# A change to a kernel

A Trainium2 kernel in raw Bass. Each change is traced through the code before it is run; then its result is given, and at the end why.

## The inputs

From the reference program:

~~~python
D_MODEL = 1024
BATCH = 1
SEQ = 256
DEPTH = 2
EPS = 1e-6
GLA_HEADS = 4
GLA_DK = 128
GLA_DV = 256
GLA_GATE_RANK = 16
GLA_GATE_TAU = 16.0
GLA_CHUNK = 64
GLA_PROJ = GLA_HEADS * (2 * GLA_DK + 2 * GLA_DV) + GLA_GATE_RANK
SWA_HEADS = 16
SWA_KV_HEADS = 4
SWA_GROUP = SWA_HEADS // SWA_KV_HEADS
SWA_HEAD_DIM = 64
SWA_WINDOW = 128
SWA_BLOCK = 128
ROT_DIM = SWA_HEAD_DIM // 4
ROPE_THETA = 500000.0
PEER_HEADS = 8
PEER_N_KEYS = 128
PEER_EXPERTS = PEER_N_KEYS * PEER_N_KEYS
PEER_TOPK = 16
PEER_QDIM = 256
PEER_BLOCK = 128
CHUNK = 64
Q_BLOCK = 128
D_FF = 4 * D_MODEL
A_HEADS = 4
A_DQK = 128
A_DV = D_MODEL // A_HEADS
B_HEADS = 8
B_NOPE = 128
B_ROPE = 64
B_VDIM = D_MODEL // B_HEADS
B_QLORA = 384
B_KVLORA = 256
ROPE_THETA_2 = 10000.0
N_A = DEPTH // 2
N_B = DEPTH - N_A
A_PROJ = A_HEADS * (2 * A_DQK + A_DV) + D_MODEL + 2 * A_HEADS
_drawn_inputs = setup_inputs
def setup_inputs(seed=0):
    out = dict(first_inputs(seed))
    for name, value in second_inputs(seed + 1).items():
        if name != "x":
            out[name + "_2"] = value
    return out
def setup_inputs(seed=0):
    import zlib
    import numpy as np
    out = dict(_drawn_inputs(seed))
    spreads = {}
    factors = {'norm_g': 3.314,
     'gla_b_g2': 4.359,
     'gla_norm_g': 7.062,
     'kv_mod_b': 6.407,
     'kv_norm_g': 8.0,
     'swa_sinks': 8.0,
     'mod_b_2': 2.682,
     'norm_g_2': 3.094,
     'a_head_norm_2': 8.0,
     'b_q_norm_2': 8.0,
     'kv_mod_b_2': 8.0,
     'kv_norm_2': 8.0,
     'kv_lora_norm_2': 8.0}
    for name, (base, spread) in spreads.items():
        noise = np.random.default_rng([zlib.crc32(name.encode()), seed]).standard_normal(out[name].shape)
        drawn = base * np.exp(spread * noise) if base else spread * noise
        out[name] = __import__('jax').numpy.asarray(drawn.astype(out[name].dtype))
    for name, factor in factors.items():
        out[name] = (out[name] * factor).astype(out[name].dtype)
    return out
~~~

## The kernel

This version passes the check below. Parts that the changes do not touch are left out, as marked.

~~~python
from contextlib import ExitStack
import numpy as np
import concourse.bass as bass
from concourse import mybir
from concourse.alu_op_type import AluOpType as ALU
ACT = mybir.ActivationFunctionType
AX = mybir.AxisListType.X
F32 = mybir.dt.float32
I32 = mybir.dt.int32
U32 = mybir.dt.uint32
F32R = mybir.dt.float32r
FP16 = mybir.dt.float16
# ... lines 13 to 15 left out
SEQ = 256
# ... lines 17 to 26 left out
SWA_H, SWA_KV, SWA_D = 16, 4, 64
# ... lines 28 to 43 left out
N_SLABS = 0
MLP_ROOM = 8192
for _name, _n in PLAN:
    START[_name] = N_SLABS
    N_SLABS += _n
SPLIT = ["gla_qk", "gla_v", "gla_og", "gla_out", "kv", "swa_q", "swa_out", "ml_qk", "ml_v", "ml_o", "ml_out", "mla_out", "peer_q0", "u0", "v0", "peer_q1", "u1", "v1", "ffn1_0", "ffn2_0", "ffn1_1", "ffn2_1"]
PLAIN = []
for _name, _n in PLAN:
    for _ in range(_n):
        PLAIN.append((PLAIN[-1] if PLAIN else 0) + (_name not in SPLIT))
TILES = 128
TILE0 = {}
_at = 0
for _name, _n in PLAN:
    if _name in SPLIT:
        TILE0[_name] = _at
        _at += 2 * _n
STRIPS = 28
FIRST_STRIPS = 7
LOOP_STRIPS = 4
MOD1 = [0, 6]
KVMOD1 = 12
MOD2 = [14, 20]
KVMOD2 = 26
SH1, SC1, G1, SH2, SC2, G2 = range(6)
V_STRIPS = [[7, 8, 12, 13], [14, 15, 16, 17]]
SIDE_STRIPS = {"swa": [9, 10, 11], "ml": [18, 19, 21], "ff_0": [20, 26, 27, 22], "mla": [23, 24, 25]}
ORDER = (list(range(FIRST_STRIPS)) + V_STRIPS[0] + SIDE_STRIPS["swa"] + V_STRIPS[1] + SIDE_STRIPS["ml"]
         + SIDE_STRIPS["ff_0"] + SIDE_STRIPS["mla"])
assert sorted(ORDER) == list(range(STRIPS))
PLACE = [ORDER.index(n) for n in range(STRIPS)]
V_FIRST = [PLACE[V_STRIPS[l][0]] for l in range(2)]
SIDE = sum(SIDE_STRIPS.values(), [])
COLS = {}
N_COLS = 0
for _name, _n in [("mod_b", STRIPS * 8), ("norm1", 32), ("kvn1", 8), ("fin", 8),
                  ("norm2", 64), ("kvn2", 8), ("b_g2", 4), ("qn", 3), ("kvl", 2), ("pos", 4)]:
    COLS[_name] = N_COLS
    N_COLS += _n
COLS_POS = COLS["pos"]
N_COLS -= 4
ROWS = {}
N_ROWS = 0
for _name, _n in [("sinks", 16), ("gates_b", 8), ("inv", ROT1 + ROT2), ("gla_norm", DV), ("head_norm", D)]:
    ROWS[_name] = N_ROWS
    N_ROWS += _n
N_ROWS_KEPT = ROWS["gla_norm"]
POOL_SLABS, HEAD_START = 6, 23.0
EXP_AT = [5, 8, 14, 20, 44]
TURN_AT, ROUTES_FROM = 46, 48
PAIRED_FROM = 16
PAIRED = 64 - PAIRED_FROM
CLEARS = 8
FIRST_CLEARS = [START["gla_v"], START["gla_og"], START["gla_out"]]
TWO_PI = 6.283185307179586
TWO_PI_A = 6.28125
TWO_PI_B = float(np.float32(round((TWO_PI - TWO_PI_A) * 2**21) / 2**21))
TWO_PI_C = float(np.float32(TWO_PI - TWO_PI_A - TWO_PI_B))
def build(nc, io, marks):
    new_marks = {}
    with ExitStack() as ctx:
        def sb(name, shape, dt=F32):
            return ctx.enter_context(nc.sbuf_tensor(name, shape, dt))
        def sem(name):
            return ctx.enter_context(nc.semaphore(name))
        with ExitStack() as scope:
            scope.enter_context(nc.sbuf_tensor("mlp_room", [P, MLP_ROOM], F32))
            mlp_hi, mlp_lo = (scope.enter_context(nc.sbuf_tensor(n, [P, DC, SEQ], F32R)) for n in ("mlp_hi", "mlp_lo"))
            hid_hi, hid_lo = (scope.enter_context(nc.sbuf_tensor(n, [P, FF // P, SEQ], F32R)) for n in ("hid_hi", "hid_lo"))
        def over_gate(name, at_):
            with ExitStack() as scope:
                scope.enter_context(nc.sbuf_tensor(f"{name}_room", [P, at_], F32))
                return scope.enter_context(nc.sbuf_tensor(name, [P, DC, SEQ], F32R))
        Y_AT, LAYER_AT, GLA_Y_AT, SWA_OWN_AT, SWA_KV_AT, ML_AT, MLA_Y_AT, GLA_LO_AT = 4096, 6144, 15392, 14336, 26816, 19696, 10880, 29088
        yT_lo = over_gate("yT_lo", Y_AT)
        gla_y, swa_y, ml_y, mla_y = (over_gate(n, at_) for n, at_ in (("gla_y", GLA_Y_AT), ("swa_y", LAYER_AT),
                                                                      ("ml_y", LAYER_AT), ("mla_y", MLA_Y_AT)))
        kv_hi, kv_lo, own_hi = (over_gate(n, at_) for n, at_ in (("kv_hi", SWA_KV_AT), ("kv_lo", LAYER_AT),
                                                                 ("own_hi", SWA_OWN_AT)))
        ml_hi, ml_lo = (over_gate(n, at_) for n, at_ in (("ml_hi", ML_AT), ("ml_lo", ML_AT + DC * SEQ)))
        gla_hi, gla_lo = over_gate("gla_hi", Y_AT), over_gate("gla_lo", GLA_LO_AT)
        gate = sb("gate", [P, KEYS * SEQ])
        ring = sb("ring", [P, RING, SLAB])
        small = sb("small", [P, 4224])
        cols = sb("cols", [P, N_COLS])
        rows = sb("rows", [P, N_ROWS_KEPT])
        subk = sb("subk", [P, 2, 2, KEYS])
        w_gates = sb("w_gates", [P, DC, 8])
        modc = sb("modc", [P, STRIPS, 8])
        strip_part = sb("strip_part", [P, 8])
        scale_c = sb("scale_c", [P, 8])
        scale_c2 = sb("scale_c2", [P, 8])
        ident = sb("ident", [P, P])
        ones = sb("ones", [P, P])
        zeros = sb("zeros", [P, P])
        iota = sb("iota", [P, P])
        token = sb("token", [P, 1])
        band = sb("band", [P, 2 * P])
        after = sb("after", [P, 2 * P])
        blockm = sb("blockm", [P, 2 * P])
        upper = sb("upper", [P, P])
        trig = sb("trig", [P, 2, NT, ROT1 + ROT2])
        stat = sb("stat", [P, 64])
        eps = sb("eps", [P, 1])
        ps = ctx.enter_context(nc.psum_tensor("ps", [P, 8, BANK], F32))
        pos_i = sb("pos_i", [P, 4], I32)
        q_i = sb("q_i", [P, NT * 40], I32)
        u_part = sb("u_part", [P, 2, SEQ])
        split_hi = sb("split_hi", [P, 2, D], F32R)
        split_lo = sb("split_lo", [P, 2, D], F32R)
        with ExitStack() as scope:
            hT = scope.enter_context(nc.sbuf_tensor("hT", [P, DC, SEQ], F32))
            x = scope.enter_context(nc.sbuf_tensor("x", [P, NT, D], F32))
        with ExitStack() as scope:
            h_parts = scope.enter_context(nc.sbuf_tensor("h_parts", [P, 2, DC, SEQ], F32R))
        hT_lo, hT_hi = h_parts[:, 0, :, :], h_parts[:, 1, :, :]
        gate_hi = sb("gate_hi", [P, 2, SEQ], F32R)
        gate_lo = sb("gate_lo", [P, 2, SEQ], F32R)
        c_loop = sb("c_loop", [P, D])[:, :]
        mod_w = sb("mod_w", [P, 2, D])
        class Area:
            def __init__(self, buf, at=0):
                self.buf, self.at = buf, at
            def take(self, *shape):
                n = int(np.prod(shape))
                ap = self.buf[:, self.at:self.at + n]
                self.at += n
                if len(shape) == 2:
                    return ap.rearrange("p (a b) -> p a b", a=shape[0])
                if len(shape) == 3:
                    return ap.rearrange("p (a b c) -> p a b c", a=shape[0], b=shape[1])
                if len(shape) == 4:
                    return ap.rearrange("p (a b c d) -> p a b c d", a=shape[0], b=shape[1], c=shape[2])
                return ap
        def bc(ap, *shape):
            return ap.to_broadcast([P, *shape])
        common = Area(gate)
        xn = common.take(NT, D)
        row = common.take(D)
        diag = common.take(8, P)
        yT = common.take(DC, SEQ)
        LAYER = common.at
        assert (LAYER, LAYER - DC * SEQ) == (LAYER_AT, Y_AT)
        fin_row = yT.rearrange("p a b -> p (a b)")[:, 0:D]
        kept = gate[:, LAYER:LAYER + NT * D].rearrange("p (a b) -> p a b", a=NT)
        vector_steps, scalar_steps, tensor_steps, gpsimd_steps = (
            sem("vector_steps"), sem("scalar_steps"), sem("tensor_steps"), sem("gpsimd_steps"))
        slab_landed = [[sem(f"slab_landed{j}_{e}") for e in range(2)] for j in range(RING)]
        slab_used = sem("slab_used")
        hi_made, lo_made = sem("hi_made"), sem("lo_made")
        gate_lo_made = sem("gate_lo_made")
        hi_free, lo_free = sem("hi_free"), sem("lo_free")
        x_kept, x_back = sem("x_kept"), sem("x_back")
        sems = {"V": vector_steps, "A": scalar_steps, "T": tensor_steps, "G": gpsimd_steps, "S": slab_used, "L": lo_free}
        cols_landed, inputs_landed = sem("cols_landed"), sem("inputs_landed")
        c_landed, x_landed, c_kept = sem("c_landed"), sem("x_landed"), sem("c_kept")
        c_row_landed, c_loop_landed = sem("c_row_landed"), sem("c_loop_landed")
        gla_in_landed = sem("gla_inputs_landed")
        head_norm_landed = sem("head_norm_landed")
        scale_landed, shift_landed, first_mod_landed = (
            [sem(f"{q}_landed{k}") for k in range(DC)] for q in ("first_scale", "first_shift", "first_mod"))
        first_mod_used = sem("first_mod_used")
        mod_landed = [sem("mod_landed0"), sem("mod_landed1")]
        mod_used = sem("mod_used")
# ... lines 208 to 228 left out
            def wait_ge(self, semaphore, value):
                if self.seen.get(id(semaphore), 0) < value:
                    self.seen[id(semaphore)] = value
                    self.eng.wait_ge(semaphore, value)
# ... lines 233 to 261 left out
        def first_loads_sync(sp):
# ... lines 263 to 266 left out
            for c in range(DC):
# ... lines 268 to 270 left out
                sp.dma_start(shift_mod[:, c, :], io["mod"][PLACE[MOD1[0] + SH1] * DC + c]).then_inc(shift_landed[c], 16)
        GLA_INPUTS = 2 * 16
        def scale_loads(eng, first, last):
            for c in range(first, last):
                eng.dma_start(first_mod[:, c, :], io["mod"][PLACE[MOD1[0] + SC1] * DC + c]).then_inc(scale_landed[c], 16)
# ... lines 276 to 296 left out
        def scale_chunk_vector(v, c):
            v.eng.wait_ge(scale_landed[c], 16)
            s = PLACE[MOD1[0] + SC1]
            chunk_product(first_mod[:, c, :], mod_b(s, c), modc[:, s, c:c + 1]).then_inc(first_mod_used, 1)
        def shift_chunk_vector(v, c):
            v.eng.wait_ge(shift_landed[c], 16)
            s = PLACE[MOD1[0] + SH1]
# ... lines 304 to 347 left out
        def side_chunks_vector(v, stage, first, last):
            for q in range(first, last):
                s, k = SIDE_STRIPS[stage][q // DC], q % DC
                n = SIDE.index(s) * DC + k
                v.eng.wait_ge(c_row_landed, 16 * (1 if stage == "swa" else 2))
# ... lines 353 to 389 left out
        def stats_scalar(a, name, after, src=None, n=D, parts=NT):
# ... lines 391 to 429 left out
        def first_scale_vector(v):
            v.wait_ge(*when("c_act"))
            scale, shift = PLACE[MOD1[0] + SC1], PLACE[MOD1[0] + SH1]
# ... lines 433 to 440 left out
            for c in range(DC):
# ... lines 442 to 445 left out
                nc.vector.scalar_tensor_tensor(out=scale_c[:, c:c + 1], in0=modc[:, scale, c:c + 1], scalar=1.0,
                                               in1=col("norm1", 0)[:, c:c + 1], op0=ALU.add, op1=ALU.mult) \
                    .then_inc(vector_steps, v.step(f"n1.scale{c}"))
        def first_turned_scalar(a):
            shift = PLACE[MOD1[0] + SH1]
            for c in range(DC):
                a.wait_ge(*when(f"n1.scale{c}"))
                a.wait_ge(*when(f"n1.turned{c // 2}"))
                nc.scalar.activation(hT[:, c, :], ps[:, c // 2, (c % 2) * SEQ:(c % 2 + 1) * SEQ], ACT.Identity,
                                     scale=scale_c[:, c:c + 1], bias=modc[:, shift, c:c + 1]) \
                    .then_inc(scalar_steps, a.step(f"n1.T{c}"))
                if c % 2:
                    a.wait_ge(*when(f"n1.T{c}"))
                    nc.scalar.activation(gla_hi[:, c - 1:c + 1, :].rearrange("p a b -> p (a b)"),
                                         hT[:, c - 1:c + 1, :].rearrange("p a b -> p (a b)"), ACT.Copy) \
# ... lines 461 to 679 left out
        def less_vector(v, name, tmp, lo, hi, b, bank, sc, sh, mark):
            v.wait_ge(*when(f"{name}.turned{b}"))
            v.wait_ge(*when(f"{mark}.hi{2 * b + 1}"))
            for c in (2 * b, 2 * b + 1):
                nc.vector.scalar_tensor_tensor(
                    out=tmp[:, c, :], in0=ps[:, bank + b, (c % 2) * SEQ:(c % 2 + 1) * SEQ], scalar=sc[:, c:c + 1],
                    in1=hi[:, c, :].bitcast(F32), op0=ALU.mult, op1=ALU.subtract) \
                    .then_inc(vector_steps, v.step(f"{mark}.less{c}"))
            for c in (2 * b, 2 * b + 1):
                v.wait_ge(*when(f"{mark}.less{c}"))
                nc.vector.tensor_scalar(lo[:, c, :], tmp[:, c, :], modc[:, PLACE[sh], c:c + 1], None, ALU.add) \
                    .then_inc(vector_steps, v.step(f"{mark}.lo{c}"))
# ... lines 692 to 751 left out
            else:
                ins = nc.vector.scalar_tensor_tensor(out=x[:, i, half(nb)], in0=xn[:, i, half(nb)], scalar=rstd,
                                                     in1=old, op0=ALU.mult, op1=ALU.add)
            ins.then_inc(vector_steps, v.step(f"{name}.x{i}{nb}"))
        def tile_residual_vector(v, name, norm, s, bank=0, returned=0):
            def part(i, nb):
                gated_vector(v, name, i, nb, bank, lambda nb, i: f"{name}.full{2 * nb + i}", False)
                added_vector(v, name, i, nb, returned)
            part(0, 0)
            part(0, 1)
            part(1, 0)
            part(1, 1)
            tile_rstd_vector(v, norm, s, 0)
        def tile_post_vector(v, name, norm, bank):
            def z(i, nb):
                gated_vector(v, name, i, nb, bank, lambda nb, i: f"{name}.ss{i}{nb}", True)
            z(0, 0)
            z(0, 1)
            tile_part_vector(v, name, 0, 0)
            tile_rstd_vector(v, name, 0, 0)
            for nb in range(2):
                added_vector(v, name, 0, nb, rstd=stat_col(0, "rstd", 0))
            tile_part_vector(v, name, 0, 1)
            z(1, 0)
            z(1, 1)
            tile_rstd_vector(v, name, 0, 1)
            added_vector(v, name, 1, 0, rstd=stat_col(0, "rstd", 1))
            added_vector(v, name, 1, 1, rstd=stat_col(0, "rstd", 1))
            if norm:
                tile_rstd_vector(v, norm, 1, 0)
        def tile_post_scalar(a, name, bank):
            spare = diag.rearrange("p a b -> p (a b)")
            for i in range(NT):
                for nb in range(2):
                    a.wait_ge(*when(f"{name}.full{2 * nb + i}"))
                    square_scalar(a, name, 0, i, nb, spare[:, half(nb)], ps[:, bank + 2 * nb + i, :])
                tile_std_scalar(a, name, 0, i, False)
        def tile_norm_vector(v, name, s=1):
            nc.vector.tensor_scalar(xn[:, 0, :], x[:, 0, :], stat_col(s, "rstd", 0), None, ALU.mult) \
                .then_inc(vector_steps, v.step(f"{name}.xn0"))
            tile_part_vector(v, name, s, 1)
            tile_rstd_vector(v, name, s, 1)
            nc.vector.tensor_scalar(xn[:, 1, half(0)], x[:, 1, half(0)], stat_col(s, "rstd", 1), None, ALU.mult) \
                .then_inc(vector_steps, v.step(f"{name}.xn1a"))
        def scale_vector(v, name, dst, gain, sc):
            nc.vector.scalar_tensor_tensor(out=dst[:, :], in0=modc[:, PLACE[sc], :], scalar=1.0, in1=gain,
                                           op0=ALU.add, op1=ALU.mult).then_inc(vector_steps, v.step(f"{name}.scale"))
        KEEP_BUSY = {"n2_0": 14, "n1_1": 16, "n2_1": 13, "m1": 32, "m2_0": 22, "m1_1": 21, "m2_1": 21,
                     "swa.q": 13, "ml.h": 11, "pq0": 12,}
        def keep_busy_tensor(t, place, bank):
            for mark in free[bank]:
                t.wait_ge(*when(mark))
            for _ in range(KEEP_BUSY[place]):
                nc.tensor.matmul(ps[:, bank, 0:P], ident[:, :], ident[:, :], start=True, stop=True)
        def tile_turn_tensor(t, name, bank, read_by):
            keep_busy_tensor(t, name, bank)
            for i in range(NT):
                for c in range(DC):
                    b = bank + c // 2
                    if i == 0 and c % 2 == 0:
                        for mark in free[b]:
                            t.wait_ge(*when(mark))
                    t.wait_ge(*when(f"{name}.xn0" if i == 0 else f"{name}.xn1a" if c < DC // 2 else f"{name}.xn1b"))
                    ins = nc.tensor.transpose(ps[:, b, (c % 2) * SEQ + i * P:(c % 2) * SEQ + (i + 1) * P],
                                              xn[:, i, c * P:(c + 1) * P], ident[:, :])
                    if i and c % 2:
                        ins.then_inc(tensor_steps, t.step(f"{name}.turned{c // 2}"))
                        free[b] = read_by(c - 1) + read_by(c)
        def chunk_vector(v, name, dst, c, bank, sc, sh, mark):
            v.wait_ge(*when(f"{name}.turned{c // 2}"))
            nc.vector.tensor_scalar(dst[:, c, :], ps[:, bank + c // 2, (c % 2) * SEQ:(c % 2 + 1) * SEQ],
                                    sc[:, c:c + 1], modc[:, PLACE[sh], c:c + 1], ALU.mult, ALU.add) \
                .then_inc(vector_steps, v.step(mark))
        def chunk_scalar(a, name, dst, c, bank, sc, sh, mark):
            a.wait_ge(*when(f"{name}.scale"))
            a.wait_ge(*when(f"{name}.turned{c // 2}"))
            nc.scalar.activation(dst[:, c, :], ps[:, bank + c // 2, (c % 2) * SEQ:(c % 2 + 1) * SEQ], ACT.Identity,
                                 scale=sc[:, c:c + 1], bias=modc[:, PLACE[sh], c:c + 1]) \
                .then_inc(scalar_steps, a.step(mark))
        def constants_gpsimd(g):
            for buf, val in ((ident, 0.0), (ones, 1.0), (zeros, 0.0), (band, 0.0), (after, 0.0),
                             (blockm, 0.0), (eps, EPS), (upper, 1.0), (gmask_f, 1.0)):
                nc.gpsimd.memset(buf[:, :], val).then_inc(gpsimd_steps, g.step())
            nc.gpsimd.memset(u_part[:, :, :].rearrange("p a n -> p (a n)"), 0.0).then_inc(gpsimd_steps, g.step("u_part_zero"))
            nc.gpsimd.iota(token[:, :], pattern=[[P, 1]], base=0, channel_multiplier=1,
                           allow_small_or_imprecise_dtypes=True).then_inc(gpsimd_steps, g.step())
            nc.gpsimd.iota(iota[:, :], pattern=[[1, P]], base=0, channel_multiplier=0,
                           allow_small_or_imprecise_dtypes=True).then_inc(gpsimd_steps, g.step())
            g.wait_ge(gpsimd_steps, g.n)
            nc.gpsimd.affine_select(out=ident[:, :], in_=ident[:, :], compare_op=ALU.not_equal, fill=1.0, base=0,
                                    pattern=[[-1, P]], channel_multiplier=1).then_inc(gpsimd_steps, g.step())
            for m in (band, after):
                nc.gpsimd.affine_select(out=m[:, P:], in_=m[:, P:], compare_op=ALU.is_ge, fill=NEG, base=0,
                                        pattern=[[-1, P]], channel_multiplier=1).then_inc(gpsimd_steps, g.step())
            nc.gpsimd.affine_select(out=band[:, 0:P], in_=band[:, 0:P], compare_op=ALU.is_ge, fill=NEG, base=-1,
                                    pattern=[[1, P]], channel_multiplier=-1).then_inc(gpsimd_steps, g.step())
            nc.gpsimd.affine_select(out=upper[:, :], in_=upper[:, :], compare_op=ALU.is_ge, fill=0.0, base=0,
# ... lines 849 to 918 left out
        def gla_tensor(t):
# ... lines 920 to 922 left out
            for c in range(DC):
                t.wait_ge(*when(f"n1.T{c}"))
                ins = nc.tensor.matmul(ps[0:16, 4, 0:SEQ], gla_wgl[:, c, :], hT[:, c, :], start=(c == 0), stop=(c == DC - 1))
# ... lines 926 to 1062 left out
        def gla_vector(v):
            v.eng.wait_ge(c_kept, 2 * 16)
            for b in range(DC // 2):
                v.wait_ge(*when(f"n1.hi{2 * b}"))
                pair = slice(2 * b, 2 * b + 2)
                nc.vector.tensor_tensor(gla_lo[:, pair, :].rearrange("p a b -> p (a b)"),
                                        hT[:, pair, :].rearrange("p a b -> p (a b)"),
# ... lines 1070 to 1168 left out
            row_from_col(v, "g1_0", modc[:, PLACE[MOD1[0] + G1], :], 0, "V")
# ... lines 1170 to 1254 left out
        def peer_score_tensor(t, l):
            split_gemm_T(t, f"pq{l}", f"peer_q{l}", 2 * PEER_H, hT_hi, hT_lo)
            for i in range(NT):
                for g in range(2 * PEER_H):
                    bk = 4 + (4 * i + g // 4) % 4
                    if g % 4 == 0:
                        for mark in free[bk]:
                            t.wait_ge(*when(mark))
                        t.wait_ge(*when(f"pq{l}.out{min(7, 2 * (g // 4) + 1)}"))
# ... lines 1264 to 1272 left out
            def u_slab(i, j):
                t.eng.wait_ge(u_drained, i * 8 + (l * 68 + j + 1))
                for e in range(2):
# ... lines 1276 to 1278 left out
                    for part in (hT_hi, hT_lo):
                        for c in range(DC):
                            nc.tensor.matmul(out, split_hi[:, e, c * P:(c + 1) * P], part[:, c, :],
                                             start=(part is hT_hi and c == 0), stop=False)
                    t.eng.wait_ge(lo_made, i * 16 + (tile + 1))
                    for c in range(DC):
                        ins = nc.tensor.matmul(out, split_lo[:, e, c * P:(c + 1) * P], hT_hi[:, c, :],
# ... lines 1286 to 1289 left out
            with t.eng.Fori(0, PAIRED_FROM // 8) as i:
                for j in range(8):
                    u_slab(i, j)
            def paired_tile(i, j, e):
# ... lines 1294 to 1296 left out
                for c in range(DC):
                    nc.tensor.matmul(ps[:, bank, :].rearrange("p (a n) -> p a n", a=2), split_hi[:, e, c * P:(c + 1) * P],
                                     h_parts[:, :, c, :], start=(c == 0), stop=False, skip_group_check=True)
                t.eng.wait_ge(lo_made, i * 16 + (tile + 1))
                for c in range(DC):
                    ins = nc.tensor.matmul(ps[:, bank, SEQ:2 * SEQ], split_lo[:, e, c * P:(c + 1) * P], hT_hi[:, c, :],
# ... lines 1303 to 1306 left out
            t.eng.wait_ge(u_drained, l * 68 + PAIRED_FROM + 2)
            for slab in range(PAIRED_FROM, 64):
                if slab == TURN_AT:
                    peer_turn_tensor(t, l)
                if slab >= ROUTES_FROM:
                    routes_group_tensor(t, 2 * l * GROUPS + slab - ROUTES_FROM)
                t.eng.wait_ge(u_added, l * PAIRED + slab - PAIRED_FROM + 1)
                if slab == PAIRED_FROM + 1:
                    t.eng.wait_ge(u_drained, l * 68 + PAIRED_FROM + 4)
# ... lines 1316 to 1323 left out
                a.eng.wait_ge(lo_free, i * (2 * per) + (tile + 1))
                nc.scalar.activation(gate_hi[:, e, :], at(gate, i, 2 * per * SEQ, (2 * j + e) * SEQ, SEQ), ACT.Copy)
            a.eng.wait_ge(slab_landed[slot][e], i * (8 * per) + 16 * (s // RING + 1))
            a.eng.wait_ge(hi_free, i * (2 * per) + (tile + 1))
            nc.scalar.activation(split_hi[:, e, :], ring[:, slot, e * D:(e + 1) * D], ACT.Copy).then_inc(hi_made, 1)
        def split_lo_gpsimd(g, name, slabs):
            for j in range(slabs):
                for e in range(2):
                    tile = TILE0[name] + 2 * j + e
                    g.wait_ge(lo_made, tile)
                    g.wait_ge(hi_made, tile + 1)
                    g.wait_ge(lo_free, tile + 1)
                    nc.gpsimd.tensor_tensor(split_lo[:, e, :], ring[:, (START[name] + j) % RING, e * D:(e + 1) * D],
                                            split_hi[:, e, :].bitcast(F32), ALU.subtract).then_inc(lo_made, 1)
        def routes_gpsimd(g, l):
            g.eng.wait_ge(routes_cleared[l], 16 * CLEARS)
            routes = io["routes"][l].rearrange("a p t -> (a p t)").unsqueeze(1)
            for b in range(BATCHES):
                g.wait_ge(*when(f"weights{l}.{b}"))
                for hh in range(PER):
                    g.wait_ge(routes_added, 16 * TOPK * ((l * BATCHES + b) * PER + hh))
                    for k in range(TOPK):
                        n = hh * TOPK + k
                        g.eng.indirect_dma_start(
                            out=routes,
                            out_offset=bass.IndirectOffsetOnAxis(ap=r_index[:, b, n:n + 1].bitcast(U32), axis=0),
                            in_=r_weight[:, b, n:n + 1], in_offset=None, compute_op=ALU.add) \
                            .then_inc(routes_added, 16)
            g.wait_ge(routes_added, 16 * HK * (l + 1))
            g.wait_ge(*when(f"sel{l}.turned"))
            for slab in range(ROUTE_RING):
                g.eng.dma_start(route_in[slab], routes_of(l, slab)).then_inc(first_routes_landed, 16)
        def routes_of(l, slab):
            return io["routes"][l][2 * slab:2 * slab + 2].rearrange("a p t -> p a t")
        def route_load_scalar(a, l, slab):
            a.eng.dma_start(route_in[slab % ROUTE_RING], routes_of(l, slab)).then_inc(route_landed[slab % ROUTE_RING], 16)
        def split_lo_vector(v, name, i, j, e):
            tile = TILE0[name] + 2 * j + e
            v.eng.wait_ge(hi_made, i * 16 + (tile + 1))
            v.eng.wait_ge(lo_free, i * 16 + (tile + 1))
            if name in ("v0", "v1"):
                nc.vector.tensor_tensor(gate_lo[:, e, :], at(gate, i, 16 * SEQ, (2 * j + e) * SEQ, SEQ),
                                        gate_hi[:, e, :].bitcast(F32), ALU.subtract).then_inc(gate_lo_made, 1)
            nc.vector.tensor_tensor(split_lo[:, e, :], ring[:, (START[name] + j) % RING, e * D:(e + 1) * D],
                                    split_hi[:, e, :].bitcast(F32), ALU.subtract).then_inc(lo_made, 1)
        def peer_score_scalar(a, l):
            tile_norm_scalar(a, f"n2_{l}", ("gla_out", "swa_out")[l],
                             lambda: split_hi_scalar(a, f"peer_q{l}", 0, 0, 0))
            a.wait_ge(x_kept, 64 * (l + 1))
            for c in range(DC):
                chunk_scalar(a, f"n2_{l}", hT_hi, c, 4, scale_c, MOD1[l] + SH2, f"pq{l}.hi{c}")
            split_hi_scalar(a, f"peer_q{l}", 0, 0, 1)
            for g in range(8):
                for e in range(2):
                    if g < 7:
                        split_hi_scalar(a, f"peer_q{l}", 0, g + 1, e)
                a.wait_ge(*when(f"pq{l}.full{g}"))
                nc.scalar.activation(peer_qT[:, 2 * g:2 * g + 2, :].rearrange("p a b -> p (a b)"),
                                     ps[:, g % 4, :], ACT.Copy).then_inc(scalar_steps, a.step(f"pq{l}.out{g}"))
            for j in range(4):
                nc.scalar.activation(stat[:, 60 + j:61 + j], zeros[:, 0:1], ACT.Copy).then_inc(u_drained, 1)
            for i in range(NT):
                if i:
                    for e in range(2):
                        split_hi_scalar(a, f"u{l}", 0, 0, e, 8)
                    if l:
                        a.wait_ge(*when(f"side{SIDE.index(MOD1[1] + G2) * DC + DC - 1}"))
                    else:
                        a.eng.wait_ge(first_mod_used, FIRST_CHUNKS + (FIRST_STRIPS - 2) * DC)
                for g in range(4):
                    a.wait_ge(*when(f"sc{l}.full{i}{g}"))
                    nc.scalar.activation(scores[:, i, 4 * g:4 * g + 4, :].rearrange("p a b -> p (a b)"),
                                         ps[:, 4 + g, :], ACT.Copy).then_inc(scalar_steps, a.step(f"sc{l}.out{i}{g}"))
            def drain(i, j):
                a.eng.wait_ge(lo_free, i * 16 + (TILE0[f"u{l}"] + 2 * j + 4))
                nc.scalar.activation(at(gate, i, 16 * SEQ, 2 * j * SEQ, 2 * SEQ), ps[:, j % 4, :], ACT.Gelu) \
                    .then_inc(u_drained, 1)
            def late_copy(i, j):
                a.eng.wait_ge(lo_free, i * 16 + (TILE0[f"u{l}"] + 2 * j + 4))
                a.eng.wait_ge(u_drained, i * 8 + (l * 68 + j + 4))
                bank = 2 * (j % 2)
                nc.scalar.activation(u_part[:, :, :], ps[:, bank:bank + 2, 0:SEQ], ACT.Copy).then_inc(u_copied, 1)
            def late_gelu(i, j):
                a.eng.wait_ge(u_added, i * 8 + (l * PAIRED + j - PAIRED_FROM + 3))
                nc.scalar.activation(at(gate, i, 16 * SEQ, 2 * j * SEQ, 2 * SEQ),
                                     u_part[:, :, :].rearrange("p a n -> p (a n)"), ACT.Gelu).then_inc(u_drained, 1)
            def weights_exp(b):
                a.wait_ge(*when(f"chosen{l}.{b}"))
                w = r_weight[:, b, :] if b < BATCHES else e_sel[:, 2, :]
                nc.scalar.activation(w, w, ACT.Exp) \
                    .then_inc(scalar_steps, a.step(f"weights{l}.exp{b}"))
            for s in range(64):
                i, j = s // 8, s % 8
                if s:
                    for e in range(2):
                        split_hi_scalar(a, f"u{l}", i, j, e, 8)
                if s in EXP_AT:
                    weights_exp(EXP_AT.index(s))
                if 0 < s <= PAIRED_FROM:
                    drain((s - 1) // 8, (s - 1) % 8)
                if s == PAIRED_FROM + 1 and l == 0:
                    a.eng.wait_ge(routes_cleared[1], 16 * CLEARS)
                if s >= PAIRED_FROM + 2:
                    late_gelu((s - 2) // 8, (s - 2) % 8)
                if s >= PAIRED_FROM + 1:
                    late_copy((s - 1) // 8, (s - 1) % 8)
            late_gelu(7, 6)
            first_tile = TILE0[f"v{l}"]
            slot = START[f"v{l}"] % RING
            def first_hi(e):
                a.eng.wait_ge(slab_landed[slot][e], 16 * (START[f"v{l}"] // RING + 1))
                a.eng.wait_ge(hi_free, first_tile + e + 1)
                nc.scalar.activation(split_hi[:, e, :], ring[:, slot, e * D:(e + 1) * D], ACT.Copy).then_inc(hi_made, 1)
            first_hi(0)
            a.eng.wait_ge(banks_free, (2 * l + 1) * GROUPS + 2)
            a.wait_ge(routes_merged, 64 * l + 1)
            route_load_scalar(a, l, ROUTE_RING)
            a.eng.wait_ge(hi_free, first_tile + 2)
            for e in range(2):
                nc.scalar.activation(gate_hi[:, e, :], gate[:, e * SEQ:(e + 1) * SEQ], ACT.Copy) \
                    .then_inc(scalar_steps, a.step(f"v{l}.gate_hi{e}"))
            late_copy(7, 7)
            first_hi(1)
            late_gelu(7, 7)
            a.seen.clear()
        def top16(v, src, left, vals, idx):
            nc.vector.max(vals[:, 0:8], src).then_inc(vector_steps, v.step())
            v.wait_ge(vector_steps, v.n)
            nc.vector.max_index(idx[:, 0:8], vals[:, 0:8], src).then_inc(vector_steps, v.step())
            nc.vector.match_replace(left, vals[:, 0:8], src, -3.0e38).then_inc(vector_steps, v.step())
            v.wait_ge(vector_steps, v.n)
            nc.vector.max(vals[:, 8:16], left).then_inc(vector_steps, v.step())
            v.wait_ge(vector_steps, v.n)
            nc.vector.max_index(idx[:, 8:16], vals[:, 8:16], left).then_inc(vector_steps, v.step())
        def peer_choose_vector(v, l):
            tile_norm_vector(v, f"n2_{l}")
            if l:
                side_strip_made(v, MOD1[1] + SC2)
            else:
                first_strip_made(v, SC2)
            scale_vector(v, f"n2_{l}", scale_c, col("norm1", 2 * l + 1), MOD1[l] + SC2)
            v.wait_ge(vector_steps, v.n)
            less_splits_vector(v, f"peer_q{l}", 0, 1)
            for b in range(DC // 2):
                less_vector(v, f"n2_{l}", hT, hT_lo, hT_hi, b, 4, scale_c, MOD1[l] + SH2, f"pq{l}")
            for b in range(1, 2 * PEER_H):
                less_splits_vector(v, f"peer_q{l}", b, b + 1)
                if l == 0:
                    first_chunks_vector(v, b + 23, b + 24)
                elif 4 <= b < 12:
                    side_chunks_vector(v, "swa", b + 12, b + 13)
            if l == 0:
                first_chunks_vector(v, 39, 40)
                trig_vector(v)
            v.wait_ge(lo_made, TILE0[f"u{l}"])
            nc.vector.tensor_copy(rank_half, iota[:, 0:TOPK]).then_inc(vector_steps, v.step())
            paced = UTiles(v, l)
            for b in range(BATCHES):
                choose_batch_vector(v, l, 0, b, paced)
            for b in range(BATCHES):
                choose_batch_vector(v, l, 1, b, paced)
            less_than_best_vector(v, l, BATCHES, e_sel[:, 2, :], PEER_H, paced)
            paced.through(EXP_AT[BATCHES] + 1)
            assert paced.weighed == BATCHES
            weights_vector(v, l, BATCHES, e_sel[:, 2, :], PEER_H)
            paced.through(TURN_AT + 1)
            selected_vector(v, l, paced)
            paced.through(ROUTES_FROM)
            for slab in range(ROUTES_FROM, 64):
                group = 2 * l * GROUPS + slab - ROUTES_FROM
                routes_group_vector(v, group)
                paced.through(slab + 1)
                if slab == ROUTES_FROM + 1:
                    v.eng.wait_ge(u_drained, l * 68 + 4 + 32)
                if slab > ROUTES_FROM:
                    hot_merge_vector(v, group - 1)
            hot_merge_vector(v, (2 * l + 1) * GROUPS - 1)
        def selected_vector(v, l, paced):
            v.wait_ge(*when(f"sel{l}.turned"))
            for n in range(2):
                nc.vector.tensor_copy(selT[:, n, :, :], ps[:, 4, n * P:(n + 1) * P].unsqueeze(2).to_broadcast([P, P, PAIR])) \
                    .then_inc(vector_steps, v.step())
            nc.vector.tensor_scalar(w_left, ps[:, 4, 2 * P:3 * P], W_SCALE, None, ALU.mult) \
                .then_inc(vector_steps, v.step(f"selT{l}"))
            nc.vector.tensor_copy(keys_half, iota[:, :]).then_inc(vector_steps, v.step())
            paced.after(1.2)
            v.wait_ge(vector_steps, v.n)
            for n in range(W_PARTS):
                nc.vector.tensor_copy(selT[:, 2 + n, :, :], w_left.unsqueeze(2).to_broadcast([P, P, PAIR])) \
                    .then_inc(vector_steps, v.step())
                v.wait_ge(vector_steps, v.n)
                if n < W_PARTS - 1:
                    nc.vector.tensor_tensor(w_left, w_left, selT[:, 2 + n, :, 0], ALU.subtract) \
# ... lines 1517 to 1565 left out
        class UTiles:
            def __init__(self, v, l):
                self.v, self.l, self.tile, self.spent, self.weighed = v, l, 2 * POOL_SLABS, 0.0, 0
            def one(self):
# ... lines 1570 to 1573 left out
                if e and slab > PAIRED_FROM:
                    u_sum_vector(v, l, slab - PAIRED_FROM - 1)
                self.tile += 1
                if self.weighed < BATCHES and self.tile == 2 * EXP_AT[self.weighed] + 3:
                    weights_vector(v, l, self.weighed, r_weight[:, self.weighed, :], PER)
                    self.weighed += 1
            def after(self, us):
                self.spent += us
                while self.spent > 0:
                    share = HEAD_START if self.tile == 2 * POOL_SLABS else 1.55 if self.tile < 2 * PAIRED_FROM else 1.2
# ... lines 1584 to 1590 left out
            def chosen(self, b):
                assert self.tile <= max(2 * EXP_AT[b], 2 * POOL_SLABS), (b, self.tile)
# ... lines 1593 to 1717 left out
        def peer_routes_vector(v, l):
# ... lines 1719 to 1723 left out
            for slab in range(1, 64):
# ... lines 1725 to 1736 left out
                if slab == 31:
# ... lines 1738 to 1740 left out
                    row_from_col(v, f"g2_{l}", modc[:, PLACE[MOD1[l] + G2], :], 5, "V")
# ... lines 1742 to 1848 left out
        def double_norm_vector(v, name, gain, sc, sh, gain2, sc2, bank, strips):
# ... lines 1850 to 1853 left out
            scale_vector(v, f"{name}.own", scale_c, gain, sc)
            v.wait_ge(vector_steps, v.n)
            for c in range(DC):
                chunk_vector(v, name, hT, c, bank, scale_c, sh, f"{name}.T{c}")
# ... lines 1858 to 2033 left out
        W = Area(gate, LAYER)
# ... lines 2035 to 2041 left out
        swa = Attention("swa", SWA_H, W, (6, 7, 0, 1, 2, 3, 4, 5))
# ... lines 2043 to 2049 left out
        def swa_tensor(t):
# ... lines 2051 to 2053 left out
            tile_gemm_M(t, "swa_q", "swa_q", 4, own_hi, hT_lo, lambda c: f"n1_1.own.hi{c}", lambda c: f"n1_1.own.lo{c}",
                        Q_BANKS)
            turn_tensor(t, "swa_k", lambda i, c: kv_s[:, i, c * P:(c + 1) * P], lambda i, c: ["swa.k_rot"], bank=4,
                        chunks=2)
            row_from_col(t, "g1_1", None, 5, "T")
            keep_busy_tensor(t, "swa.q", 4)
            turn_tensor(t, "swa_qt", lambda i, c: q_s[:, i, c * P:(c + 1) * P], lambda i, c: ["swa.q_rot"], bank=4)
# ... lines 2061 to 2065 left out
            scores_tensor(t, swa, products, ["swa_k.T1", "swa_qt.T7"])
            def values(kt, h):
                return kv_s[:, kt, 256 + SWA_D * (h // 4):256 + SWA_D * (h // 4 + 1)]
            turn_shares_tensor(t, swa, 0, 0, 4)
            half_values_tensor(t, swa, values, 0, 0)
            half_values_tensor(t, swa, values, 0, 1)
            turn_shares_tensor(t, swa, 1, 0, 4)
            half_values_tensor(t, swa, values, 1, 0)
            turn_shares_tensor(t, swa, 1, 4, 8)
            half_values_tensor(t, swa, values, 1, 1)
            turn_tiles_tensor(t, "swa_o", q_s, lambda i, c: f"swa.oc{i}.{c // 4}", bank=4)
            out_gemm_tensor(t, "swa_out", "swa_o", swa_y)
        def swa_scalar(a):
            tile_norm_scalar(a, "n1_1", "peer0.res", lambda: splits_scalar(a, "kv", 0, 1))
            def own(c0, c1):
                for c in range(c0, c1):
                    a.wait_ge(*when("n1_1.own.scale"))
                    a.wait_ge(*when(f"n1_1.kv.less{c | 1}"))
                    chunk_scalar(a, "n1_1", own_hi, c, 4, scale_c, MOD1[1] + SH1, f"n1_1.own.hi{c}")
# ... lines 2085 to 2099 left out
            softmax_scalar(a, swa, sinks=True)
# ... lines 2101 to 2103 left out
        def swa_vector(v):
            tile_norm_vector(v, "n1_1")
            scale_vector(v, "n1_1", scale_c2, col("kvn1"), KVMOD1 + 1)
            scale_vector(v, "n1_1.own", scale_c, col("norm1", 2), MOD1[1] + SC1)
            v.wait_ge(vector_steps, v.n)
            def kv_less(b):
                less_vector(v, "n1_1", kvT, kv_lo, kv_hi, b, 4, scale_c2, KVMOD1, "n1_1.kv")
            def own_less(b):
                less_vector(v, "n1_1", hT, hT_lo, own_hi, b, 4, scale_c, MOD1[1] + SH1, "n1_1.own")
# ... lines 2113 to 2124 left out
            side_chunks_vector(v, "swa", 0, 2)
# ... lines 2126 to 2130 left out
            nc.vector.tensor_copy(stat[:, 63:64], stat[:, 63:64]).then_inc(vector_steps, v.step("swa.k_rot"))
            side_chunks_vector(v, "swa", 2, 4)
            for b in range(5, 8):
                less_splits_vector(v, "swa_q", b, b + 1)
                side_chunks_vector(v, "swa", b - 1, b)
            row_from_col(v, "g1_1", modc[:, PLACE[MOD1[1] + G1], :], 5, "V")
            side_chunks_vector(v, "swa", 7, 8)
# ... lines 2138 to 2142 left out
            nc.vector.tensor_copy(stat[:, 63:64], stat[:, 63:64]).then_inc(vector_steps, v.step("swa.q_rot"))
            turned_vector(v, "swa_qt", qT_s, bank=4)
            softmax_vector(v, swa, q_s, SWA_D ** -0.5, lambda i: band[:, P:2 * P] if i == 0 else band[:, :],
# ... lines 2146 to 2150 left out
            side_chunks_vector(v, "swa", 8, 12)
            for n in range(12, 18):
                less_splits_vector(v, "swa_out", n - 10, n - 9)
                if n < 16:
                    side_chunks_vector(v, "swa", n, n + 1)
# ... lines 2156 to 2201 left out
        def mlstm_tensor(t):
# ... lines 2203 to 2206 left out
            for i in range(NT):
                for c in range(DC):
                    ins = nc.tensor.matmul(ps[:, 4, 8 * i:8 * i + 8], hT[:, c, i * P:(i + 1) * P], w_gates[:, c, :],
# ... lines 2210 to 2241 left out
        def mlstm_scalar(a):
# ... lines 2243 to 2246 left out
            for c in range(DC):
                chunk_scalar(a, "m1", ml_hi, c, 4, scale_c, MOD2[0] + SH1, f"m1.hi{c}")
                if c == 1:
                    splits_scalar(a, "ml_qk", 1, 2)
            for c in range(DC):
                a.wait_ge(*when(f"m1.less{c | 1}"))
                chunk_scalar(a, "m1", hT, c, 4, scale_c, MOD2[0] + SH1, f"m1.T{c}")
# ... lines 2254 to 2294 left out
        def mlstm_vector(v):
            tile_norm_vector(v, "m1")
            scale_vector(v, "m1", scale_c, col("norm2", 0), MOD2[0] + SC1)
            v.wait_ge(vector_steps, v.n)
            less_splits_vector(v, "ml_qk", 0, 1)
            for b in range(DC // 2):
                less_vector(v, "m1", ml_tmp, ml_lo, ml_hi, b, 4, scale_c, MOD2[0] + SH1, "m1")
# ... lines 2302 to 2522 left out
        def mlp_scalar(a, l, after_):
# ... lines 2524 to 2527 left out
            for c in range(DC):
                chunk_scalar(a, f"m2_{l}", mlp_hi, c, 4, scale_c, MOD2[l] + SH2, f"m2_{l}.hi{c}")
# ... lines 2530 to 2570 left out
        def mlp_vector(v, l):
            tile_norm_vector(v, f"m2_{l}")
            side_strip_made(v, MOD2[l] + SC2)
            scale_vector(v, f"m2_{l}", scale_c, col("norm2", 4 * l + 2), MOD2[l] + SC2)
            v.wait_ge(vector_steps, v.n)
            less_splits_vector(v, f"ffn1_{l}", 0, 1)
            for b in range(DC // 2):
                less_vector(v, f"m2_{l}", hT, mlp_lo, mlp_hi, b, 4, scale_c, MOD2[l] + SH2, f"m2_{l}")
# ... lines 2579 to 2640 left out
        def mla_tensor(t):
            tile_turn_tensor(t, "m1_1", 0, lambda c: [f"m1_1.kv.T{c}", f"m1_1.T{c}"])
            gemm_M(t, "qa", "qa", DC, 4, LORA_Q, hT, lambda c: [f"m1_1.T{c}"], bank=4)
# ... lines 2644 to 2846 left out
        def _(pool):
# ... lines 2848 to 2858 left out
            for l in range(2):
                for i in range(NT):
                    for nb in range(2):
                        g.wait_ge(*when(f"{('gla_out', 'swa_out')[l]}.x{i}{nb}"))
                        pool.dma_start(io["x_kept"][:, i, half(nb)], x[:, i, half(nb)]).then_inc(x_kept, 16)
                if l:
                    side_loads_gpsimd(g, "swa", 2)
# ... lines 2866 to 2871 left out
                pool.wait_ge(x_kept, 64 * (l + 1))
                for i in range(NT):
                    pool.dma_start(kept[:, i, :], io["x_kept"][:, i, :]).then_inc(x_back, 16)
                g.wait_ge(*when(f"peer{l}.full"))
                c_row_load(pool, l)
                side_loads_gpsimd(g, ("swa", "ml")[l], 0, (2, 3)[l])
# ... lines 2878 to 2912 left out
        def _(pe):
# ... lines 2914 to 2917 left out
            tile_turn_tensor(t, "n2_0", 4, lambda c: [f"pq0.less{c}"])
            keep_busy_tensor(t, "pq0", 0)
# ... lines 2920 to 2996 left out
def kernel(**inputs):
# ... lines 2998 to 3001 left out
    for _ in range(2):
        nc = bacc.Bacc("TRN2", target_bir_lowering=False, num_devices=1)
        io = {name: nc.dram_tensor(f"in_{name}", a.shape, mybir.dt.from_np(a.dtype), kind="ExternalInput").ap()
              for name, a in arrays.items()}
        io["out"] = nc.dram_tensor("out_x", (P, NT, D), F32, kind="ExternalOutput").ap()
        io["c_kept"] = nc.dram_tensor("c_kept", (2, D), F32, kind="Internal").ap()
        io["routes"] = [nc.dram_tensor(f"routes{l}", (KEYS, KEYS, P), F32, kind="Internal").ap() for l in range(2)]
        io["x_kept"] = nc.dram_tensor("x_kept", (P, NT, D), F32, kind="Internal").ap()
# ... lines 3010 to 3013 left out
~~~

## The check

Each version is built for the chip and then run in the instruction-level simulator with its race detector on. The run must end, and the outputs must be finite and agree with the reference within bounds. A version can fail by a data race, a semaphore race, a deadlock, NaN or inf, wrong values, a read of memory that it has not written, or a refusal by the build. The simulator fills memory that was never written with NaN and refuses most reads of bytes that still belong to an earlier tile.

## Change 1, to the kernel above

~~~diff
--- before.py
+++ after.py
@@ -156,7 +156,8 @@
             x = scope.enter_context(nc.sbuf_tensor("x", [P, NT, D], F32))
         with ExitStack() as scope:
             h_parts = scope.enter_context(nc.sbuf_tensor("h_parts", [P, 2, DC, SEQ], F32R))
-        hT_lo, hT_hi = h_parts[:, 0, :, :], h_parts[:, 1, :, :]
+        hT_hi, hT_lo = h_parts[:, 0, :, :], h_parts[:, 1, :, :]
+        h_rest = x[:, :, :].rearrange("p a b -> p (a b)").rearrange("p (c n) -> p c n", n=SEQ)
         gate_hi = sb("gate_hi", [P, 2, SEQ], F32R)
         gate_lo = sb("gate_lo", [P, 2, SEQ], F32R)
         c_loop = sb("c_loop", [P, D])[:, :]
@@ -797,7 +798,7 @@
             nc.vector.scalar_tensor_tensor(out=dst[:, :], in0=modc[:, PLACE[sc], :], scalar=1.0, in1=gain,
                                            op0=ALU.add, op1=ALU.mult).then_inc(vector_steps, v.step(f"{name}.scale"))
         KEEP_BUSY = {"n2_0": 14, "n1_1": 16, "n2_1": 13, "m1": 32, "m2_0": 22, "m1_1": 21, "m2_1": 21,
-                     "swa.q": 13, "ml.h": 11, "pq0": 12,}
+                     "swa.q": 13, "ml.h": 11, "pq0": 2}
         def keep_busy_tensor(t, place, bank):
             for mark in free[bank]:
                 t.wait_ge(*when(mark))
@@ -1369,7 +1370,6 @@
         def peer_score_scalar(a, l):
             tile_norm_scalar(a, f"n2_{l}", ("gla_out", "swa_out")[l],
                              lambda: split_hi_scalar(a, f"peer_q{l}", 0, 0, 0))
-            a.wait_ge(x_kept, 64 * (l + 1))
             for c in range(DC):
                 chunk_scalar(a, f"n2_{l}", hT_hi, c, 4, scale_c, MOD1[l] + SH2, f"pq{l}.hi{c}")
             split_hi_scalar(a, f"peer_q{l}", 0, 0, 1)
@@ -1464,8 +1464,9 @@
             scale_vector(v, f"n2_{l}", scale_c, col("norm1", 2 * l + 1), MOD1[l] + SC2)
             v.wait_ge(vector_steps, v.n)
             less_splits_vector(v, f"peer_q{l}", 0, 1)
+            v.eng.wait_ge(x_kept, 64 * (l + 1))
             for b in range(DC // 2):
-                less_vector(v, f"n2_{l}", hT, hT_lo, hT_hi, b, 4, scale_c, MOD1[l] + SH2, f"pq{l}")
+                less_vector(v, f"n2_{l}", h_rest, hT_lo, hT_hi, b, 4, scale_c, MOD1[l] + SH2, f"pq{l}")
             for b in range(1, 2 * PEER_H):
                 less_splits_vector(v, f"peer_q{l}", b, b + 1)
                 if l == 0:
~~~

### Trace

1. The hunks in order.
- Hunk 1 swaps the names. `hT_hi` becomes `h_parts[:, 0]` and `hT_lo` becomes `h_parts[:, 1]`. A new view `h_rest` covers `x`, shaped [P, 8, 256].
- Hunk 2 sets the "pq0" filler count from 12 to 2 matmuls.
- Hunk 3 removes the ScalarE wait on `x_kept` in `peer_score_scalar`.
- Hunk 4 adds that wait on VectorE in `peer_choose_vector` and makes `less_vector` use `h_rest` as its temporary.

2. Addresses. One scope allocates `hT` (8 x 256 x 4 = 8192 bytes per partition) and then `x` (2 x 1024 x 4 = 8192). The scope closes and `h_parts` (16384 bytes) takes the same place. Half 0 lies on `hT` and half 1 on `x`. Before the change, `hT_lo` was on `hT` and `hT_hi` on `x`. Now `hT_hi` is on `hT` and `hT_lo` on `x`, the same bytes as `h_rest`. The grouping "(c n)" with n=256 gives c=8, so the shape is legal.

3. Is dropping the ScalarE wait safe? `chunk_scalar(... hT_hi, c ...)` now writes `hT` bytes, which the x_kept DMAs do not read. For l=0, the earlier PE reads of `hT` (`gla_wgl` matmuls) precede the n2_0 transposes in PE order. The ScalarE write waits for `n2_0.turned`. That closes it.

4. Does VectorE wait before it overwrites `x`? The four DMAs per layer each add 16, so the full count is 64 for l=0 and 128 for l=1. The added `v.eng.wait_ge(x_kept, 64 * (l + 1))` requires the complete count. Increments of layer 1 start only after `swa_out.x..`, so they cannot fill layer 0's count. The pool's DMAs wait on `gla_out.x{i}{nb}`, which VectorE issued earlier, so there is no cycle. The xn reads of the `x` bytes that a trip overwrites precede its `turned`, for which `less_vector` waits.

5. Inside `less_vector`, the trips b=0..3 write chunks 2b and 2b+1 of `h_rest`. They wait for `less{c}`, then write `hT_lo` chunk c over the same bytes with the same indices. This is the same in-place form as the old `hT`/`hT_lo` pair. The operands are SBUF F32 input and F32R output on VectorE, as before.

6. The paired U matmuls read `h_parts[:, :, c, :]`. Columns 0:256 now receive hi*hi and columns 256:512 receive hi*lo. The further `split_lo` times `hT_hi` goes to `SEQ:2 * SEQ`. Before, the halves held hi*lo and hi*hi plus lo*hi. `late_copy` takes 0:SEQ, and the lines that add the other half are left out. The sum of the halves is the same either way.

7. "pq0" with 2 fillers: the loop still waits for every mark in `free[0]`, and its product is overwritten later by a start matmul. It affects timing only.

8. Which other code uses the renamed `hT_lo`? `swa_vector` has `less_vector(v, "n1_1", hT, hT_lo, own_hi, b, 4, scale_c, MOD1[1] + SH1, "n1_1.own")`, and `swa_tensor` passes `hT_lo` to the `swa_q` product. Both lines are unchanged, but their `hT_lo` now lies on `x`.

9. Is `x` live there? After peer 0, the `added_vector` steps write the residual stream into `x`. n1_1 normalises it, and `swa_out` later makes `x{i}{nb}` from `old` plus the branch. The line that sets `old` is left out. Another source can be tested against the layout. `kept` is at gate column 6144, and `kv_lo` is at `LAYER_AT` = 6144, so swa overwrites it. DRAM `x_kept` holds the stream from before peer 0, and layer 1's save comes only after `swa_out.x`. So `x` is the only place that holds the current stream.

10. Trips of own_less: b=0 writes `hT_lo` chunks 0 and 1, which are `x[:, 0, 0:512]`. b=1 writes `x[:, 0, 512:1024]`. b=3 writes `x[:, 1, 512:1024]`. All of `x` then holds rounding remainders of the normalised input. `swa_out` adds its branch to those remainders, and the residual stream is lost for every later layer.

11. Would a race or NaN show sooner? The own_less writes wait for `n1_1.turned{b}`, which follows every xn read of the bytes that trip b overwrites. Later reads of `x` are after the `swa_q` products and the softmax, through chained step marks. The PE reads of `hT_lo` end before `swa_out.full`, ahead of the rewrite of `x`. The bytes are finite and written, so no NaN arises. `mlstm` and the peer layers likewise use the bytes in order.

12. Weighing: the peer part of the move is consistently ordered, with its waits in place. The swa layer's unchanged use of `hT_lo` destroys the live residual on every schedule, with ordered accesses. The forecast is a run that ends with finite output far from the reference. The left-out `old` line is the only reservation.

Verdict before the run: it gives wrong values (chance of passing: 4 in 100).

### Result

The version failed with a data race.

~~~text
RaceCondition: Single-core race (core 0)
WRITE(gate_hi) without proper synchronization with prior op READ(h_parts) which is PE instruction #3579, but this WRITE is only synchronized with PE instructions through #3578.
Prior Instruction I-17501 :  PE Matmult out=[dt.float32@ps_set+1792:[[4096, 128], [1, 256]]] in=[dt.float32r@h_parts_set+256:[[4096, 128], [1, 256]], dt.float32r@split_lo_set+1152:[[2048, 128], [1, 128]]] start_tensor_calc=False stop_tensor_calc=False tile_size=(128, 128) tile_position=(0, 0) 
Current Instruction I-3450 : ACT Activation out=[dt.float32r@gate_hi_set+256:[[512, 128], [1, 256]]] in=[dt.float32@gate_set+256:[[32768, 128], [1, 256]], 0, 1, 0] func=ActivationFunctionType.Copy  update:S[scalar_steps]++1
~~~

## Trying a fix

`gate_hi` is allocated after the `h_parts` scope closes, so it starts on the same bytes: `gate_hi_set+256` is `h_parts_set+256`, half 0, chunk 1. PE instruction #3579 multiplies `split_lo` by that chunk (bank 3, columns 256 on). I-3450, the ACT copy for e=1, is ordered only through #3578, because `peer_score_scalar` waits for `hi_free`. That sufficed while half 0 was `hT_lo`, which only the `split_hi` products read. Hunk 1 put `hT_hi` there, read until the tile's last `split_lo` product. The copy needs `lo_free` at `first_tile + 2`, the count that frees the last U tile; waiting there keeps the new layout. Steps 8 to 10 name a second slip: swa's `hT_lo` now overwrites `x`. Both swa lines must name half 0, now `hT_hi`.

~~~diff
--- before.py
+++ after.py
@@ -1439,5 +1439,5 @@
             a.wait_ge(routes_merged, 64 * l + 1)
             route_load_scalar(a, l, ROUTE_RING)
-            a.eng.wait_ge(hi_free, first_tile + 2)
+            a.eng.wait_ge(lo_free, first_tile + 2)
             for e in range(2):
                 nc.scalar.activation(gate_hi[:, e, :], gate[:, e * SEQ:(e + 1) * SEQ], ACT.Copy) \
@@ -2053,5 +2053,5 @@
             tile_gemm_M(t, "kv", "kv", 2, kv_hi, kv_lo, lambda c: f"n1_1.kv.hi{c}", lambda c: f"n1_1.kv.lo{c}", (0, 1),
                         width=BANK)
-            tile_gemm_M(t, "swa_q", "swa_q", 4, own_hi, hT_lo, lambda c: f"n1_1.own.hi{c}", lambda c: f"n1_1.own.lo{c}",
+            tile_gemm_M(t, "swa_q", "swa_q", 4, own_hi, hT_hi, lambda c: f"n1_1.own.hi{c}", lambda c: f"n1_1.own.lo{c}",
                         Q_BANKS)
             turn_tensor(t, "swa_k", lambda i, c: kv_s[:, i, c * P:(c + 1) * P], lambda i, c: ["swa.k_rot"], bank=4,
@@ -2111,5 +2111,5 @@
                 less_vector(v, "n1_1", kvT, kv_lo, kv_hi, b, 4, scale_c2, KVMOD1, "n1_1.kv")
             def own_less(b):
-                less_vector(v, "n1_1", hT, hT_lo, own_hi, b, 4, scale_c, MOD1[1] + SH1, "n1_1.own")
+                less_vector(v, "n1_1", hT, hT_hi, own_hi, b, 4, scale_c, MOD1[1] + SH1, "n1_1.own")
             less_splits_vector(v, "kv", 0, 1)
             kv_less(0)
~~~

The `gate_hi` copies now follow every `split_lo` product of the last U tile. No deadlock should follow: `late_copy(7, 7)`, just after, already waits for what is likely the same `lo_free` count, and the last tile needs neither copy. The swa lines regain their old bytes, so `x` survives. The risk lies in left-out lines: `gate_lo` and `c_loop` also lie on half 0, and a `c_loop` load or first `gate_lo` write guarded by `hi_free` would race. A pass is more likely than not. Chance of passing: 73 in 100.

The patched version passed the check.

The run confirms that the patched version has no race the check can see and agrees with the reference; it was not run on a chip. The `lo_free` wait cures the fault and keeps every hunk of change 1, but the `gate_hi` copies can no longer overlap the last tile's `split_lo` products. The lines that raise `hi_free` and `lo_free` are left out: that the `hi_free` wait orders the copy only through #3578 is read from the message, and that `lo_free` counts whole tiles is read from the printed waits and fits the pass. The two swa lines were not run alone, so their need rests on the code. The risk forecast for `gate_lo` and `c_loop`, a guess at left-out lines, did not show.

## Why change 1 failed

The rule comes from the message and the code: a write over aliased bytes must be ordered after their last reader. Before the change the `hi_free` wait was enough: the last readers of half 0 were the `h_parts[:, :, c, :]` products, which precede the tile's `split_lo` products. The `lo_free` wait in `late_copy(7, 7)` stood after the copies and could not protect them. The Trainium skill's big-picture page calls unsynchronised access to one memory by independent engines a real hazard, so the products could come out wrong on a chip too.

The trace in hindsight. Step 2 stopped too early: "`h_parts` (16384 bytes) takes the same place" was never carried on to the buffers allocated after that scope closed. By size, `gate_hi` (2048 bytes), `gate_lo` (2048) and `c_loop` (4096) cover half 0, and `mod_w` (8192) covers half 1. Step 3 rightly cleared the dropped ScalarE wait, which the patched version also lacks, but neither it nor a later step asked who next overwrites `hT_hi`. Step 6 had even noted that `split_lo` multiplies `hT_hi`.

Step 11's "peer layers likewise use the bytes in order" and step 12's "consistently ordered" are false. Step 12's forecast of a run that ends with finite output, and the verdict of wrong values, are false too: the race stopped the run.

The second fault, named in steps 8 to 10, follows from the printed aliases and is likely, but no run showed it: the layer 0 peer meets the race first, and the patched version mends both together.

To carry over. When a name is moved on a shared region, as by this swap, list every buffer allocated over that region, those made after its scope closes included, and check that each overwrite is ordered after the last reader of the name now lying there. Then check every unchanged use of a moved name against what is live on its new bytes.
